# A change to a kernel

A Trainium2 kernel in Tile. Each change is traced through the code before it is run; then its result is given, and at the end why.

## The inputs

From the reference program:

~~~python
D_MODEL = 2048
BATCH = 1
SEQ = 256
DEPTH = 2
HEAD_DIM = 64
RWKV_HEADS = 16
NSA_HEADS = 16
D_RWKV = RWKV_HEADS * HEAD_DIM
D_NSA = NSA_HEADS * HEAD_DIM
D_MIX = D_RWKV + D_NSA
DECAY_LORA = 96
AAA_LORA = 96
MV_LORA = 64
GATE_LORA = 256
GN_EPS = 64e-5
NSA_KV_HEADS = 4
NSA_KV = NSA_KV_HEADS * HEAD_DIM
CMP_BLOCK = 32
CMP_STRIDE = 16
CMP_HIDDEN = 256
SEL_BLOCK = 64
N_SELECT = 8
WINDOW = 512
Q_BLOCK = 128
ROPE_THETA = 10000.0
NEG = -1e30
FORCE = 1e4
D_FF = 4 * D_MODEL
LN_EPS = 1e-5
DN_ALPHA = (2 * DEPTH) ** 0.25
DN_BETA = (8 * DEPTH) ** -0.25
RWKV_COLS = 3 * D_RWKV + DECAY_LORA + AAA_LORA + GATE_LORA
NSA_COLS = D_NSA + 6 * NSA_KV + 3 * NSA_HEADS
IN_COLS = RWKV_COLS + NSA_COLS
kernel_name = "hymba_rwkv7_nsa_deepnorm_adaln"
_drawn_inputs = setup_inputs
def setup_inputs(seed: int = 0) -> dict:
    key = jax.random.key(seed)
    keys = iter(jax.random.split(key, 40))
    nrm = lambda shape, s: jax.random.normal(next(keys), shape, jnp.float32) * s
    unif = lambda shape, lo, hi: jax.random.uniform(next(keys), shape, jnp.float32, lo, hi)
    L, D = DEPTH, D_MODEL
    return {
        "x": nrm((BATCH, SEQ, D), 1.0),
        "c": nrm((BATCH, D), 1.0),
        "w_ada": nrm((L, D, 6 * D), 0.2 * D ** -0.5),
        "b_ada": nrm((L, 6 * D), 0.02),
        "w_in": nrm((L, D, IN_COLS), D ** -0.5),
        "rwkv_mu": unif((L, RWKV_COLS), 0.0, 1.0),
        "rwkv_w0": unif((L, D_RWKV), -6.5, -1.5),
        "rwkv_w2": nrm((L, DECAY_LORA, D_RWKV), 0.5 * DECAY_LORA ** -0.5),
        "rwkv_a0": nrm((L, D_RWKV), 0.1),
        "rwkv_a2": nrm((L, AAA_LORA, D_RWKV), 0.5 * AAA_LORA ** -0.5),
        "rwkv_g2": nrm((L, GATE_LORA, D_RWKV), GATE_LORA ** -0.5),
        "rwkv_k_k": 0.85 + nrm((L, D_RWKV), 0.05),
        "rwkv_k_a": 1.0 + nrm((L, D_RWKV), 0.05),
        "rwkv_r_k": nrm((L, RWKV_HEADS, HEAD_DIM), 0.1),
        "rwkv_lnx_g": 1.0 + nrm((L, D_RWKV), 0.05),
        "rwkv_lnx_b": nrm((L, D_RWKV), 0.02),
        "rwkv_v0": nrm((L - 1, D_RWKV), 0.1),
        "rwkv_v1": nrm((L - 1, D_RWKV, MV_LORA), D_RWKV ** -0.5),
        "rwkv_v2": nrm((L - 1, MV_LORA, D_RWKV), 0.5 * MV_LORA ** -0.5),
        "nsa_cmp_pos": nrm((L, 2, CMP_BLOCK, HEAD_DIM), 0.1),
        "nsa_cmp_w1": nrm((L, 2, CMP_BLOCK * HEAD_DIM, CMP_HIDDEN), (CMP_BLOCK * HEAD_DIM) ** -0.5),
        "nsa_cmp_w2": nrm((L, 2, CMP_HIDDEN, HEAD_DIM), CMP_HIDDEN ** -0.5),
        "w_out": nrm((L, D_MIX, D), DN_BETA * D_MIX ** -0.5),
        "ln1_g": 1.0 + nrm((L, D), 0.05),
        "ln1_b": nrm((L, D), 0.02),
        "mlp_w1": nrm((L, D, D_FF), D ** -0.5),
        "mlp_w2": nrm((L, D_FF, D), DN_BETA * D_FF ** -0.5),
        "ln2_g": 1.0 + nrm((L, D), 0.05),
        "ln2_b": nrm((L, D), 0.02),
    }
def setup_inputs(seed=0):
    import zlib
    import numpy as np
    out = dict(_drawn_inputs(seed))
    spreads = {}
    factors = {'rwkv_w2': 8.0,
     'rwkv_a0': 6.341,
     'rwkv_k_k': 6.233,
     'rwkv_k_a': 5.112,
     'rwkv_lnx_g': 5.844,
     'rwkv_lnx_b': 8.0,
     'rwkv_v0': 8.0,
     'nsa_cmp_pos': 5.565}
    for name, (base, spread) in spreads.items():
        noise = np.random.default_rng([zlib.crc32(name.encode()), seed]).standard_normal(out[name].shape)
        drawn = base * np.exp(spread * noise) if base else spread * noise
        out[name] = __import__('jax').numpy.asarray(drawn.astype(out[name].dtype))
    for name, factor in factors.items():
        out[name] = (out[name] * factor).astype(out[name].dtype)
    return out
~~~

## The kernel

This version passes the check below. Parts that the changes do not touch are left out, as marked.

~~~python
import math
from contextlib import ExitStack, nullcontext
import numpy as np
import concourse.bacc as bacc
import concourse.bass as bass
import concourse.tile as tile
from concourse import mybir
from concourse.bass_utils import run_bass_kernel_spmd
FT = mybir.dt.float32
FR = mybir.dt.float32r
I32 = mybir.dt.int32
AF = mybir.ActivationFunctionType
OP = mybir.AluOpType
PSUM = bass.MemoryType.PSUM
D, T, NL, FF = 2048, 256, 2, 8192
ALPHA = float((2 * NL) ** 0.25)
LN_EPS, GN_EPS = 1e-5, 64e-5
NEG = -1e30
NC_CMP = 15
NS = 20
G1 = 7
LAM = -0.5 * math.exp(-0.5)
KORD = [0, 1, 2, 3, 8, 9, 10, 11, 12, 13, 14, 15, 4, 5, 6, 7]
PAIRS = [(4 * (2 * (j // 4)) + j % 4, 4 * (2 * (j // 4) + 1) + j % 4) for j in range(8)]
VOFF, _o = {}, 0
for _n, _w in (("bada", 96), ("mu", 28), ("w0", 8), ("a0", 8), ("kk", 8), ("ka", 8), ("rk", 8), ("lg", 8), ("lb", 8),
               ("v0", 8), ("l1g", 16), ("l1b", 16), ("l2g", 16), ("l2b", 16)):
    VOFF[_n] = (_o, _w)
    _o += _w
NV = _o
# ... lines 31 to 36 left out
NCST = _o
def constants():
    f = np.float32
    c = np.zeros((128, NCST), f)
    def put(n, v):
        o, w = COFF[n]
        c[:, o:o + w] = v
# ... lines 44 to 57 left out
    put("cos", np.tile(np.cos(ang).T, (4, 1)))
    put("sin", np.tile(np.sin(ang).T, (4, 1)))
# ... lines 60 to 72 left out
    put("o2048", f(1.0 / 2048))
    return c
def lay_out(a):
    f = np.float32
# ... lines 77 to 85 left out
    RW, NB = 3520, 3520 + 1024
# ... lines 87 to 90 left out
    order += list(range(2048, 3072))
    rk = lambda p: list(range(p * 128, p * 128 + 128)) + list(range(1024 + p * 128, 1024 + p * 128 + 128))
    order += [i for p in range(4) for i in rk(p)]
    for i in (0, 1, 2, 4):
        order += list(range(NB + i * 256, NB + i * 256 + 256))
    order += [i for p in range(4, 8) for i in rk(p)]
    order += list(range(NB + 768, NB + 1024)) + list(range(NB + 1280, NB + 1536))
    for j in range(8):
        for h in PAIRS[j]:
            order += list(range(RW + h * 64, RW + h * 64 + 64))
    order = np.array(order)
    assert len(order) == 6144
    w = np.concatenate([a["w_in"], np.zeros((NL, D, 1), f)], 2)[:, :, order]
    def normal(w):
        l, k, n = w.shape
        return w.reshape(l, k // 1024, 8, 128, n // 128, 128).transpose(0, 4, 1, 3, 2, 5).reshape(l, -1, 128, 1024)
    def kout(w, g):
        l, k, n = w.shape
        return w.reshape(l, k // (128 * g), g, 128, n).transpose(0, 1, 3, 2, 4).reshape(l, -1, 128, g * n)
    w0 = w[:1, :, :NS * 128].reshape(1, 8, 2, 128, NS // 4, 2, 256).transpose(0, 1, 4, 3, 5, 2, 6).reshape(1, -1, 128, 1024)
    win = [np.concatenate([w0, normal(w[:1, :, NS * 128:4608])], 1),
# ... lines 112 to 115 left out
    w = a["w_out"][:, np.array(rows)].reshape(NL, 16, 128, D)[:, KORD].reshape(NL, D, D)
    out["wout"] = np.concatenate([np.concatenate([normal(w[:1, :, :1024]), kout(w[1:, :, :1024], 1)], 0), normal(w[..., 1024:])], 1)
    w = a["mlp_w1"]
    out["w1"] = np.concatenate([kout(w[..., :1024], 1), normal(w[..., 1024:])], 1)
    w = a["mlp_w2"]
    out["w2"] = np.concatenate([normal(w[:, g * 2048:(g + 1) * 2048]) for g in range(4)], 1)
    ch = lambda v: v.reshape(NL, -1, 128).transpose(0, 2, 1)
    vec = np.zeros((NL, 128, NV), f)
    def put(n, v, l=slice(None)):
        o, wd = VOFF[n]
        vec[l, :, o:o + wd] = v
    put("bada", ch(a["b_ada"]))
    rcols = np.concatenate([order[:2560], order[3584:4608]])
    mu = np.concatenate([a["rwkv_mu"], np.zeros((NL, 6128 - 3520 + 1), f)], 1)[:, rcols]
    put("mu", ch(mu))
    for n, s in (("w0", "w0"), ("a0", "a0"), ("kk", "k_k"), ("ka", "k_a"), ("rk", "r_k"), ("lg", "lnx_g"), ("lb", "lnx_b")):
        put(n, ch(a["rwkv_" + s].reshape(NL, -1)))
    put("v0", a["rwkv_v0"].reshape(8, 128).T, 1)
    for n, s in (("l1g", "ln1_g"), ("l1b", "ln1_b"), ("l2g", "ln2_g"), ("l2b", "ln2_b")):
        put(n, ch(a[s]))
    out["vec"] = vec
    out["cst"] = constants()
    wa2 = np.stack([a["rwkv_w2"].reshape(NL, 96, 8, 128), a["rwkv_a2"].reshape(NL, 96, 8, 128)], 3)
    out["wa2"] = np.ascontiguousarray(wa2.transpose(0, 2, 1, 3, 4)).reshape(NL, 8, 96, 256)
    out["g2"] = np.ascontiguousarray(a["rwkv_g2"].reshape(NL, 2, 128, 8, 128).transpose(0, 3, 2, 1, 4)).reshape(NL, 8, 128, 256)
    out["v1"] = np.ascontiguousarray(a["rwkv_v1"].reshape(8, 128, 64).transpose(1, 0, 2)).reshape(128, 512)
    out["v2"] = np.ascontiguousarray(a["rwkv_v2"].reshape(64, 1024))
    out["cw1"] = np.ascontiguousarray(a["nsa_cmp_w1"].reshape(NL, 2, 4, 4, 128, 256).transpose(0, 1, 2, 4, 3, 5)).reshape(NL, 2, 4, 128, 1024)
    out["cw2"] = np.ascontiguousarray(a["nsa_cmp_w2"].reshape(NL, 2, 2, 128, 64).transpose(0, 3, 1, 2, 4)).reshape(NL, 128, 256)
    pos = a["nsa_cmp_pos"].reshape(NL, 2, 16, 2, 64).transpose(0, 4, 1, 3, 2).reshape(NL, 64, 64)
    out["pos"] = np.concatenate([pos, pos], 1)
    return {k: np.ascontiguousarray(v, dtype=f) for k, v in out.items()}
def tile_trunk(tc, ap, outT, dbg=None):
    nc = tc.nc
    V, A, G, PE, SY = nc.vector, nc.scalar, nc.gpsimd, nc.tensor, nc.sync
    with ExitStack() as ctx:
        sb = ctx.enter_context(tc.tile_pool(name="sb", bufs=1))
        psp = ctx.enter_context(tc.tile_pool(name="psp", bufs=1, space=PSUM))
        drp = ctx.enter_context(tc.tile_pool(name="drp", bufs=1, space=bass.MemoryType.DRAM))
        BUFS = {"S": 52, "OG": 4, "wf": 5, "wh": 4, "wl": 4, "UR": 8, "TM": 8, "BK": 8, "SV": 2, "QB": 2, "ZV": 2, "Us": 2, "rk": 4, "sh": 2,
                "loa": 1, "loc": 1, "sm": 1, "pc": 2, "tya": 6, "tyc": 6, "tyn": 8,}
        def st(tag, shape, dt=FT, name=None):
            if dbg is not None:
                dbg.setdefault("_sz", {})
                dbg["_sz"][tag] = max(dbg["_sz"].get(tag, 0), int(np.prod(shape[1:])) * 4 * BUFS.get(tag, 1))
            return sb.tile(shape, dt, name=name or tag, tag=tag, bufs=BUFS.get(tag, 1))
        def slab(dt=FT, name="slab"):
            return st("S", [128, T], dt, name)
        def mx(th, shape, name="mx"):
            return psp.tile(shape, FT, name=name, tag="mx" + th, bufs=1 if th in "mn" else 2)
        def accb(shape, name="acc", tag="acc"):
            return psp.tile(shape, FT, name=name, tag=tag, bufs=2)
        def tiny(th, n, dt=FT):
            return st("ty" + th, [128, n], dt)
        cst = st("cst", [128, NCST])
        SY.dma_start(cst, ap["cst"])
        cs = lambda n: cst[:, COFF[n][0]:COFF[n][0] + COFF[n][1]]
        ident = cs("ident")
        Dt = st("Dt", [128, 32, 32])
        G.memset(Dt, 0.0)
        ax_d = drp.tile([128, 16, T], FT, name="ax_d")
        v_d = [drp.tile([128, 8, T], FT, name=f"v_d{l}") for l in range(NL)]
        def mm(o, l, r, start=True, stop=True):
            return PE.matmul(o, l, r, start=start, stop=stop, skip_group_check=True)
        def dump(name, t):
            if dbg and name in dbg:
                SY.dma_start(dbg[name], t)
        def split(hi_src, lo_src=None):
            hi, lo = slab(FR, "hi"), slab(FR, "lo")
            A.copy(hi, hi_src)
            V.tensor_sub(lo, lo_src if lo_src is not None else hi_src, hi.bitcast(FT))
            return hi, lo
        def unit(src):
            wf = st("wf", [128, 1024])
            SY.dma_start(wf, src)
            out = []
            for i in range(2):
                wh, wl = st("wh", [128, 512], FR), st("wl", [128, 512], FR)
                s = slice(i * 512, i * 512 + 512)
                with tc.high_priority(1000000):
                    A.copy(wh, wf[:, s])
                    V.tensor_sub(wl, wf[:, s], wh.bitcast(FT))
                out.append((wh, wl))
            def part(o, n=128):
                s = slice(o % 512, o % 512 + n)
                return out[o // 512][0][:, s], out[o // 512][1][:, s]
            return part
        def mm3(o, w, x, first, last):
            (wh, wl), (xh, xl) = w, x
            mm(o, wh, xh, first, False)
            mm(o, wl, xh, False, False)
            mm(o, wh, xl, False, last)
        fill, done, count = [None], [0], [0]
        def block(src, u0, xs, evict, rot=False, prio=500000):
            bank = accb([128, 2, T])
            acc = bank[:, 0]
            for u in range(2):
                w = unit(src[u0 + u])
                for k in range(8):
                    mm3(acc, w(k * 128), xs[u * 8 + k], u + k == 0, u * 8 + k == 15)
                if fill[0]:
                    fill[0](1)
                count[0] += 1
            with tc.high_priority(prio):
                evict(acc, bank[:, 1]) if rot else evict(acc)
        def kouter(src, u0, xs, evict):
            accs = [accb([128, 2, T], tag=t) for t in ("acc", "acc", "mxc", "mxc")]
            for kt in range(16):
                w = unit(src[u0 + kt])
                for b in range(8):
                    mm3(accs[b // 2][:, b % 2], w(b * 128), xs[kt], kt == 0 and b % 2 == 0, kt == 15)
            with tc.high_priority(500000):
                for b in range(8):
                    evict(b, accs[b // 2][:, b % 2])
        def start(src, hs, ahead, sums):
            lead = (x for g in range(1, 8) for x in ahead(g))
            n, steps, off = 0, 0, 1
            for g in range(8):
                for j, s in enumerate(sums):
                    if j % 2 == 0:
                        w = unit(src[g * len(sums) // 2 + j // 2])
                    bank = accb([128, 2, T], tag=("acc", "mxc", "mxa")[j % 3])
                    for k in range(2):
                        for i in range(2):
                            mm3(bank[:, i], w(j % 2 * 512 + k * 256 + i * 128), hs[2 * g + k], k + i == 0, k == 1)
                            n += 1
                            while steps < off + n // len(sums):
                                next(lead, None)
                                steps += 1
# ... lines 245 to 247 left out
                        else:
                            V.tensor_add(s, s, bank)
        def rsqrt(y, v, t):
            V.tensor_scalar(y.bitcast(I32), v.bitcast(I32), -0.5, 1597463007.0, op0=OP.mult, op1=OP.add)
            for _ in range(3):
                V.tensor_mul(t, y, y)
                V.scalar_tensor_tensor(t, t, -0.5, v, op0=OP.mult, op1=OP.mult)
                V.scalar_tensor_tensor(y, t, 1.5, y, op0=OP.add, op1=OP.mult)
        def head_rsqrt(th, sq, ind, floor):
            tp = mx(th, [128, 2, 2], "tp")
            for i in range(2):
                mm(tp[:, i], sq[:, i * 128:i * 128 + 128], ind)
            v, y, t = tiny(th, 4), tiny(th, 4), tiny(th, 4)
            V.tensor_scalar(v, tp.rearrange("p a b -> p (a b)"), floor, None, op0=OP.max)
            rsqrt(y, v, t)
            ex = st("ex" + th, [128, 4, 64])
            V.tensor_copy(ex, y[:, :, None].to_broadcast([128, 4, 64]))
            b = mx(th, [128, T], "rb")
            for i in range(2):
                PE.transpose(b[:, i * 128:i * 128 + 128], ex[:, 2 * i:2 * i + 2].rearrange("p a b -> p (a b)"), ident)
            return b
        vecs, mods, modh = [], [], st("modh", [128, 96])
        for l in range(NL):
            v = st(f"vec{l}", [128, NV])
            SY.dma_start(v, ap["vec"][l])
            vecs.append(v)
            mods.append((st(f"mod{l}", [128, 96]), modh))
        def vc(l, n, i=None, w=1):
            o, wd = VOFF[n]
            return vecs[l][:, o:o + wd] if i is None else vecs[l][:, o + i:o + i + w]
        def cond_half(h, after):
            cb, th = st("SV", [128, 1024], name="cond"), st("QB", [128, 1024], name="condt")
            src = ap["c"]
            SY.dma_start(cb, bass.AP(tensor=src.tensor, offset=src.offset + h * 1024, ap=[[0, 128], [1, 1024]]))
            A.activation(th, cb, AF.Tanh, scale=0.5)
            with tc.issue_after(after):
                V.scalar_tensor_tensor(cb, th, 1.0, cb, op0=OP.add, op1=OP.mult)
            return cb
        gate = [None]
        def ada(l, b, h, cb):
            wa = st("QB", [128, 1024], name="wa")
            SY.dma_start(wa, ap["wada"][l, b, :, h * 1024:h * 1024 + 1024])
            mod, half = mods[l]
            init = vc(l, "bada", b) if h == 0 else half[:, b:b + 1]
            dst = (half if h == 0 else mod)[:, b:b + 1]
            with tc.issue_after(gate[0]) if gate[0] else nullcontext():
                V.tensor_tensor_reduce(wa, wa, cb, 0.5, init, OP.mult, OP.add, dst)
        MODG = {n: i * 16 for i, n in enumerate(("sh_m", "sc_m", "gt_m", "sh_f", "sc_f", "gt_f"))}
        def md(l, n, i=0, w=16):
            return mods[l][0][:, MODG[n] + i:MODG[n] + i + w]
        cT, cTt = st("cT", [128, 16]), tiny("n", 16)
        SY.dma_start(cT, ap["cT"])
        A.activation(cTt, cT, AF.Tanh, scale=0.5)
        V.scalar_tensor_tensor(cT, cTt, 1.0, cT, op0=OP.add, op1=OP.mult)
        V.tensor_scalar(cT, cT, 0.5, None, op0=OP.mult)
        one_sc = st("osc0", [128, 16])
        hs = []
        def ada_pe(src, u0, dst, bank, tag, n, gs):
            gv = bank([128, 512], "gv")
            for q in range(4):
                ws = []
                for u in range(4 * q // n, 4 * (q + 1) // n):
                    w = st(tag, [128, n, 512], name="wap")
                    part = src[u0 + u * n // 2].rearrange("p (a b) -> p a b", a=2)
                    SY.dma_start(w, part if n == 2 else part[:, u % 2:u % 2 + 1])
                    ws += [w[:, k] for k in range(n)]
                def part_mm(c):
                    kt = 4 * q + c
                    return mm(gv[c * 32:c * 32 + 32], cT[:, kt:kt + 1].to_broadcast([128, 32]), ws[c], q == 0, q == 3).ins
                with tc.issue_after(part_mm(3)), tc.high_priority(3000000):
                    for c in range(3):
                        part_mm(c)
                yield
            w = 512 // len(gs)
            for i, g in enumerate(gs):
                gs[i] = st(g, [128, w], name="gs")
                A.copy(gs[i], gv[:, i * w:i * w + w])
            gt = gv.rearrange("p (a b) -> p a b", a=4)
            for i in range(4):
                PE.transpose(gt[:, i], gs[i * 128 // w][:, i * 128 % w:i * 128 % w + 128], ident)
            V.tensor_reduce(dst, gt[:, :, 0:128:32], axis=mybir.AxisListType.X, op=OP.add)
        def first(g):
            m4 = tiny("n", 4)
            yield from ada_pe(ap["wad0"], 8 * g, m4, lambda *a: mx("nm"[g % 2], *a), "UR", 1, ["QN"])
            xs = []
            for kt in (2 * g, 2 * g + 1):
                xs.append(st("BK", [128, T], name="xin"))
                SY.dma_start(xs[-1], ap["xT"][:, kt])
            with tc.high_priority(2000000):
                operands(g, m4, xs)
        def operands(g, m4, xs):
            ks = slice(2 * g, 2 * g + 2)
            V.tensor_add(md(0, "sh_m")[:, ks], m4[:, 0:2], vc(0, "bada", MODG["sh_m"] + 2 * g, 2))
            V.tensor_add(md(0, "sc_m")[:, ks], m4[:, 2:4], vc(0, "bada", MODG["sc_m"] + 2 * g, 2))
            V.tensor_scalar(one_sc[:, ks], md(0, "sc_m")[:, ks], 1.0, None, op0=OP.add)
            for kt, x in zip((2 * g, 2 * g + 1), xs):
                hi, lo, h = slab(FR, "hhi"), slab(FR, "hlo"), st("sh", [128, T + 1], name="h")
                A.activation(hi, x, AF.Identity, bias=md(0, "sh_m", kt, 1), scale=one_sc[:, kt:kt + 1])
                V.tensor_scalar(h[:, :T], x, one_sc[:, kt:kt + 1], md(0, "sh_m", kt, 1), op0=OP.mult, op1=OP.add)
                V.tensor_sub(lo, h[:, :T], hi.bitcast(FT))
                hs.append((hi, lo))
        for l in range(NL):
            dv = st(f"dv", [128, 28 + 8 * 5], name="dv")
# ... lines 351 to 356 left out
            def shifted(acc, b, dst):
                t = st("sh", [128, T + 1], name="sht")
                G.memset(t[:, 0:1], 0.0)
                A.mul(t[:, 1:T + 1], acc, vc(l, "mu", b))
                V.scalar_tensor_tensor(dst, acc, omu[:, b:b + 1], t[:, 0:T], op0=OP.mult, op1=OP.add)
            lora, vT, rkt = {}, [None] * 8, {}
            def ev0(b, acc):
                t = st(f"lx{b}", [128, T]) if b < 4 else slab(name="vT") if b < 12 else st("rk", [128, T])
                shifted(acc, b, t)
                if b < 4:
                    lora[b] = t
                elif b < 12:
                    vT[b - 4] = t
                else:
                    rkt[b - 12] = t
            if l == 0:
                with tc.manual_schedule(engines={PE.engine}):
                    for _ in first(0):
                        pass
                    sums = [st("TM", [128, 2, T], name="sum") for _ in range(6)]
                    pair = st("SV", [128, 2, 2, T], name="sum")
                    sums += [pair[:, 0], pair[:, 1]] + [st("TM", [128, 2, T], name="sum") for _ in range(2)]
                    start(win, hs, first, sums)
                for b in range(16):
# ... lines 381 to 396 left out
            if l > 0:
                v1 = st("QB", [128, 8, 64], name="v1")
                v2 = st("QB", [64, 1024], name="v2")
                SY.dma_start(v2, ap["v2"])
                SY.dma_start(v1, ap["v1"].rearrange("p (a b) -> p a b", a=8))
# ... lines 402 to 406 left out
                for p in range(8):
                    vf = st("BK", [128, T], name="vf")
                    SY.dma_start(vf, v_d[0][:, p])
                    z = mx("nm"[p % 2], [128, T], "pv2")
# ... lines 411 to 420 left out
            def rwkv_a(pi, p, r, k, H):
                vt = slab(name="vt")
                SY.dma_start(vt, v_d[l][:, pi])
                wa = st("loa", [96, 256], name="wa2")
                SY.dma_start(wa, ap["wa2"][l, pi])
                zw, za = mx("a", [128, T], "zw"), mx("a", [128, T], "za")
                mm(zw, wa[:, 0:128], lora[0][0:96])
                mm(za, wa[:, 128:256], lora[1][0:96])
                th, cum, P = st("a1", [128, T]), st("a2", [128, T]), st("a3", [128, 4, 65])
                Pi = th
# ... lines 431 to 454 left out
                A.copy(bk[64:128, :, 2], bk[64:128, :, 0])
                V.scalar_tensor_tensor(sq, r, vc(l, "rk", pi), kp, op0=OP.mult, op1=OP.mult)
                halves = [(slice(h * 64, h * 64 + 64), slice(64 - h * 64, 128 - h * 64)) for h in range(2)]
                mts = [mx("a", [128, 4, 128], "mt") for h in range(2)]
                for h, (me, ot) in enumerate(halves):
                    ur, tm = st("UR", [128, 4, 128]), st("TM", [128, 4, 128])
                    H["UR"][p][h], H["TM"][p][h] = ur, tm
                    G.memset(tm, 0.0)
                    V.tensor_mul(ur[me, :, 0:64], c4(kkn)[me], P[me, :, 0:64])
                    V.tensor_mul(ur[me, :, 64:128], c4(r)[me], P[me, :, 1:65])
                for c in range(4):
                    for h, (me, ot) in enumerate(halves):
                        mm(mts[h][:, c], bk[me, c, h:h + 2].rearrange("p a b -> p (a b)"), H["UR"][p][h][me, c])
                for h, (me, ot) in enumerate(halves):
                    ur, tm, mt = H["UR"][p][h], H["TM"][p][h], mts[h]
                    rm = cs("rmask")
                    V.tensor_mul(ur[ot], mt[ot], rm[ot, None, :].to_broadcast([64, 4, 128]))
# ... lines 472 to 478 left out
                    for c in range(4):
                        PE.transpose(tp[:, c], bk[me, c, h:h + 2].rearrange("p a b -> p (a b)"), ident[me, me])
                    bt = st("BK", [128, 4, 64])
                    H["BK"][p][h] = bt
                    A.copy(bt, tp)
                vp = mx("a", [64, 4, 2, 64], "vp")
                for c in range(4):
                    mm(vp[:, c].rearrange("p a b -> p (a b)"), vt[:, c * 64:c * 64 + 64], cs("cent"))
                A.copy(H["SV"][0][64:128, p], vp[:, :, 0])
                A.copy(H["SV"][1][0:64, p], vp[:, :, 1])
                bp = mx("a", [128, T], "bonus")
                mm(bp, cs("bones"), sq)
                V.tensor_mul(vt, bp, vt)
                H["bv"][p] = vt
            def rwkv_b(H):
                Mu, Tt = st("QB", [128, 32, 32], name="Mu"), st("QB", [128, 32, 32], name="Tt")
                V.transpose(Mu.rearrange("p a b -> p (a b)"), Dt.rearrange("p a b -> p (a b)"))
                G.memset(Tt, 0.0)
                G.memset(Tt.rearrange("p a b -> p (a b)")[:, 0:1024:33], 1.0)
                tmp = st("Sc", [128, 256], name="fs")
                for j in range(31):
# ... lines 500 to 503 left out
                    V.tensor_sub(Tt[:, j + 1:32, 0:w], Tt[:, j + 1:32, 0:w], x)
                O1 = st("QB", [128, 32, 32], name="O1")
                V.transpose(O1.rearrange("p u t -> p t u"), Tt)
                for h in range(2):
                    for q in range(2):
                        r0 = h * 64 + q * 32
                        for p in range(4):
                            (A.copy if q == 0 else V.tensor_copy)(H["TM"][p][h][r0:r0 + 32, :, q * 32:q * 32 + 32],
                                                                 O1[r0:r0 + 32, p * 4:p * 4 + 4])
                O2 = st("QB", [128, 32, 32], name="O2")
                V.transpose(O2.rearrange("p u c -> p c u"), Tt.rearrange("p i c -> p c i"))
                for h in range(2):
                    q0, q1 = h * 64, h * 64 + 32
                    hp = mx("c", [128, 4, 4, 32], "hp")
                    for p in range(4):
                        for c in range(4):
                            mm(hp[q1:q1 + 32, p, c], H["TM"][p][h][q0:q0 + 32, c, 32:64], O2[q0:q0 + 32, p * 4 + c])
                    hsb = st("QB", [128, 4, 4, 32], name="hsb")
                    A.copy(hsb[q1:q1 + 32], hp[q1:q1 + 32])
                    xp = mx("c", [128, 4, 4, 32], "xp")
                    for p in range(4):
                        for c in range(4):
                            mm(xp[q0:q0 + 32, p, c], hsb[q1:q1 + 32, p, c], H["TM"][p][h][q1:q1 + 32, c, 32:64])
                    for p in range(4):
                        A.mul(H["TM"][p][h][q0:q0 + 32, :, 32:64], xp[q0:q0 + 32, p], -1.0)
            def rwkv_c(H):
                SV = H["SV"]
                og = H["og"] = [st("OG", [128, T], name="og") for _ in range(4)]
                Sc = st("Sc", [128, 4, 64])
                G.memset(Sc, 0.0)
                for h in range(2):
                    G.memset(SV[h][h * 64:h * 64 + 64, :, 0], 0.0)
                for c in range(4):
                    up = mx("c", [128, 4, 64], "up")
                    for p in range(4):
                        for h in range(2):
                            mm(up[h * 64:h * 64 + 64, p], H["UR"][p][h][:, c, 0:64], SV[h][:, p, c])
                    us = st("Us", [128, 4, 64])
                    A.copy(us, up)
                    zp = mx("c", [128, 4, 64], "zp")
                    for p in range(4):
                        for h in range(2):
                            mm(zp[h * 64:h * 64 + 64, p], H["TM"][p][h][:, c, 0:64], us[:, p])
                    ZV = [st(f"ZV", [128, 4, 64]) for _ in range(2)]
                    for h in range(2):
                        me, ot = slice(h * 64, h * 64 + 64), slice(64 - h * 64, 128 - h * 64)
                        G.tensor_copy(ZV[h][ot], SV[h][ot, :, c])
                        if h == 0:
                            A.mul(ZV[h][me], zp[me], -1.0)
                        else:
                            V.tensor_scalar(ZV[h][me], zp[me], -1.0, None, op0=OP.mult)
                    if c < 3:
                        sp = mx("c", [128, 4, 64], "sp")
                        for p in range(4):
                            for h in range(2):
                                mm(sp[h * 64:h * 64 + 64, p], H["BK"][p][h][:, c], ZV[h][:, p])
                        t = st("Us", [128, 4, 64], name="snew")
                        V.tensor_add(t, sp, Sc)
# ... lines 562 to 601 left out
            def half_in(half):
                H = {"UR": [[None] * 2 for _ in range(4)], "TM": [[None] * 2 for _ in range(4)], "BK": [[None] * 2 for _ in range(4)],
# ... lines 604 to 615 left out
            def half_out(half, H):
                rwkv_b(H)
                rwkv_c(H)
                rwkv_out(H, half)
            def mid_ada(g):
                m4 = st("m4", [128, 4])
                if g < G1:
                    yield from ada_pe(ap["wad1"], 8 * g, m4, lambda *a: mx("m", *a), "wf", 2, ["S", "S"])
                else:
                    yield from ada_pe(ap["wad1"], 8 * g, m4, lambda *a: mx("c", *a), "UR", 1, ["QN"])
                o = 32 + 4 * g
                V.tensor_add(mods[0][0][:, o:o + 4], m4, vc(0, "bada", o, 4))
            ada_gen = (x for g in range(12 if l == 0 else 0) for x in mid_ada(g))
            def extra(n):
                for _ in range(n):
                    next(ada_gen, None)
                    done[0] += 1
            def spread(n):
                want[0] += 4 * G1 / (72 - 2 * NS)
                while done[0] < min(int(want[0]), 4 * G1):
                    extra(1)
# ... lines 637 to 639 left out
            def rope(acc, rp, dst):
                x = st("n1", [128, T], name="rx")
                A.copy(x, acc)
                mm(rp, cs("rot"), x, False, True)
                V.tensor_mul(x, x, cs("cos"))
                s = st("n2", [128, T], name="rsn")
                V.tensor_mul(s, rp, cs("sin"))
                V.tensor_add(dst, x, s)
# ... lines 648 to 662 left out
            def compress_in(kv):
                kcp = st("QN", [128, 16, 4, 16], name="kcp")
                G.memset(kcp[:, :, :, NC_CMP:16], 0.0)
                for g in range(4):
                    rows = slice((g % 2) * 64, (g % 2) * 64 + 64)
                    for jj in range(2):
                        src = cin[kv][g // 2]
                        s = bass.AP(tensor=src.tensor, offset=src[rows, jj:jj + 1].offset, ap=[[src.ap[0][0], 64], [2, 16], [16, NC_CMP]])
                        V.tensor_add(kcp[jj * 64:jj * 64 + 64, :, g, 0:NC_CMP], s, pos[rows, kv, jj, :, None].to_broadcast([64, 16, NC_CMP]))
                return kcp
            def compress(kv, kcp):
                hid = mx("n", [128, 256], "hid")
                for q in range(4):
                    w = st("wf", [128, 4, 256], name="cw1")
                    SY.dma_start(w, ap["cw1"][l, kv, q].rearrange("p (a b) -> p a b", a=4))
                    for j in range(4):
# ... lines 679 to 724 left out
            for q in range(8):
                w = unit(win[u + q])
                for k in range(2):
                    xh, xl = hs[2 * q + k]
                    wh, wl = w(k * 512, 512)
                    for i in range(2):
                        c = slice(i * 128, i * 128 + 128)
                        mm(va[i], xh[:, c], wh, q + k == 0, False)
                        mm(va[i], xl[:, c], wh, False, False)
                        mm(va[i], xh[:, c], wl, False, q + k == 8)
            u += 8
            Vt = []
            for i in range(2):
                Vt.append([slab(name="Vt") for _ in range(2)])
                for a in range(2):
                    A.copy(Vt[i][a], va[i][:, a * T:a * T + T])
            last_ins, last_max = [None], [None]
            def attend(j, q):
# ... lines 743 to 767 left out
                o = mx("n", [128, T], "ot")
                mm(o, vcb[:, gp], cts, True, False)
                am = cs("amask")
                rows = [slice(h * 64, h * 64 + 64) for h in range(2)]
                for br in range(2):
# ... lines 773 to 775 left out
                    if last_max[0]:
                        tc.add_manual_dep(ins, last_max[0].name, mybir.DependencyInfo(mybir.DependencyClass.Sync, mybir.DependencyReason.DATA), reason="pair")
# ... lines 778 to 781 left out
                    P = st("a9" if br else "sm", [128, 2, 384], name="P")
# ... lines 783 to 795 left out
                    for i in range(2):
# ... lines 797 to 802 left out
                        last_ins[0] = (A.copy if i == 0 else V.tensor_copy)(pts, pt).ins
                        out = lambda h: mm(o[rows[h], 128 * i:T], Vt[i][br][:, gp * 128 + h * 64:gp * 128 + h * 64 + 64], pts[:, h], False, i == 1)
                        with tc.issue_after(out(0).ins), tc.high_priority(3000000):
                            out(1)
                mix[8 + j] = q
                A.copy(q, o)
            for j in range(8):
                q = st("rk" if j < 4 else "S", [128, T], name="q")
                block(win, u, hs, lambda acc, rp: rope(acc, rp, q), True)
                u += 2
# ... lines 813 to 815 left out
            mix = [split(mix[j]) for j in KORD]
            cc = [cond_half(h, last_ins[0]) for h in range(2)]
            assert u == 96
            if dbg:
# ... lines 820 to 823 left out
            def norm_start():
                return {"t": [], "s0": None, "sd": None, "sq": None}
            def add_sq(N, d):
                if N["sq"] is None:
                    N["sq"] = st("a3", [128, T], name="sq")
                    A.activation(N["sq"], d, AF.Square)
                else:
                    x = st("a7", [128, T], name="d2")
                    A.activation(x, d, AF.Square)
                    V.tensor_add(N["sq"], N["sq"], x)
            def norm_add(N, t):
                m = len(N["t"])
                N["t"].append(t)
                if m == 1:
                    N["s0"] = st("a1", [128, T], name="s0")
                    V.tensor_add(N["s0"], N["t"][0], t)
                elif 1 < m < 8:
                    V.tensor_add(N["s0"], N["s0"], t)
                if m == 7:
                    mp = mx("n", [128, T], "m0p")
                    mm(mp, cs("o1024").to_broadcast([128, 128]), N["s0"])
                    N["m0"] = st("a2", [128, T], name="m0")
                    A.copy(N["m0"], mp)
                    for x in N["t"]:
                        V.tensor_sub(x, x, N["m0"])
                        add_sq(N, x)
                elif m >= 8:
                    V.tensor_sub(t, t, N["m0"])
                    if m == 8:
                        N["sd"] = st("a5", [128, T], name="sd")
                        V.tensor_copy(N["sd"], t)
                    elif m < 15:
                        V.tensor_add(N["sd"], N["sd"], t)
                    if m < 15:
                        add_sq(N, t)
                if m == 14:
                    tp = N["tp"] = mx("n", [128, 2, 2], "ltp")
                    for a, x in enumerate((N["sd"], N["sq"])):
                        for i in range(2):
                            mm(tp[:, a, i:i + 1], x[:, i * 128:i * 128 + 128], cs("o2048"), a + i == 0, False)
            def keep_warm(ins, n):
                idle = mx("c", [128, T], "idle")
                with tc.issue_after(ins):
                    for _ in range(n):
                        mm(idle, ident, cst[:, 0:T])
            def norm_end(N, emit, last=False):
                with tc.high_priority(3000000):
                    tp = N["tp"]
                    sq = st("a7", [128, T], name="d2")
                    A.activation(sq, N["t"][15], AF.Square)
                    for a, x in enumerate((N["t"][15], sq)):
                        for i in range(2):
                            ins = mm(tp[:, a, i:i + 1], x[:, i * 128:i * 128 + 128], cs("o2048"), False, a + i == 2).ins
                    if not last:
                        keep_warm(ins, 4)
                    dm, v, t, ab = (tiny("n", n) for n in (2, 2, 2, 4))
                    A.activation(t, tp[:, 0], AF.Square)
                    V.tensor_copy(dm, tp[:, 0])
                    V.scalar_tensor_tensor(v, tp[:, 1], LN_EPS, t, op0=OP.add, op1=OP.subtract)
                    rsqrt(ab[:, 0:2], v, t)
                    V.tensor_mul(ab[:, 2:4], ab[:, 0:2], dm)
                    AB = mx("m", [128, 2, 2, 128], "AB")
                    for a in range(2):
                        for i in range(2):
                            ins = PE.transpose(AB[:, a, i], ab[:, 2 * a + i:2 * a + i + 1].to_broadcast([128, 128]), ident).ins
                    if not last:
                        keep_warm(ins, 3)
                fl = lambda x: x.rearrange("p a b -> p (a b)")
                A_, B_ = fl(AB[:, 0]), fl(AB[:, 1])
                if last:
                    cp = st("SV", [128, 2, T], name="ABs")
                    A.copy(cp.rearrange("p a b -> p (a b)"), AB.rearrange("p a i b -> p (a i b)"))
                with tc.manual_schedule(engines={A.engine}) if last else nullcontext():
                    for m in range(16):
                        d = N["t"][m]
                        if last and m % 3 == 2:
                            G.tensor_mul(d, d, cp[:, 0])
                            G.tensor_sub(d, d, cp[:, 1])
                        else:
                            V.tensor_mul(d, d, A_)
                            V.tensor_sub(d, d, B_)
                        emit(m, d)
            def affine(n, g, b, sc, sh):
                dvv = st("dv", [128, 4, 16], name=n)
                o = tiny("n", 16)
                V.tensor_scalar(o, sc, 1.0, None, op0=OP.add)
                V.tensor_mul(dvv[:, 0], g, o)
                V.tensor_mul(dvv[:, 1], b, o)
                V.tensor_add(dvv[:, 1], dvv[:, 1], sh)
                V.tensor_scalar(dvv[:, 2], g, ALPHA, None, op0=OP.mult)
                V.tensor_scalar(dvv[:, 3], b, ALPHA, None, op0=OP.mult)
                return dvv
            def modulated(m, xn, dv4, hs):
                hi, lo, h = slab(FR, "hhi"), slab(FR, "hlo"), st("sh", [128, T + 1], name="h")
                A.activation(hi, xn, AF.Identity, bias=dv4[:, 1, m:m + 1], scale=dv4[:, 0, m:m + 1])
                V.tensor_scalar(h[:, :T], xn, dv4[:, 0, m:m + 1], dv4[:, 1, m:m + 1], op0=OP.mult, op1=OP.add)
                hs.append((hi, lo))
                return V.tensor_sub(lo, h[:, :T], hi.bitcast(FT))
            ada_todo = [(0, b) for b in range(80, 96)] + [(1, b) for b in range(76)] if l == 0 else [(1, b) for b in range(76, 96)]
            quota = [0.0, len(ada_todo) / 121 if l == 0 else 0.2]
            def some_ada(n):
                quota[0] += n * quota[1]
                while quota[0] >= 1:
                    quota[0] -= 1
                    if ada_todo:
                        al, b = ada_todo.pop(0)
                        for h in range(2):
                            ada(al, b, h, cc[h])
            og1 = st("og1", [128, 16])
            V.tensor_scalar(og1, md(l, "gt_m"), 1.0, None, op0=OP.add)
            N = norm_start()
            res = [st("UR", [128, 2, T], name="res") for _ in range(8)]
            def ev_out(m, acc):
                x = st("BK", [128, T], name="axr")
                if l == 0:
                    SY.dma_start(x, ap["xT"][:, m])
                    A.mul(x, x, ALPHA)
                else:
                    SY.dma_start(x, ax_d[:, m])
                t = res[m // 2][:, m % 2]
                V.scalar_tensor_tensor(t, acc, og1[:, m:m + 1], x, op0=OP.mult, op1=OP.add)
                norm_add(N, t)
            if l > 0:
                some_ada(20)
            dv4 = affine("aff1", vc(l, "l1g"), vc(l, "l1b"), md(l, "sc_f"), md(l, "sh_f"))
            wout = ap["wout"][l]
            if l > 0:
                kouter(wout, 0, mix, ev_out)
            for m in range(8 if l > 0 else 0, 16):
                block(wout, 2 * m, mix, lambda acc: ev_out(m, acc), prio=3000000 if m == 15 else 500000)
                if l == 0 and m < 6:
                    some_ada(1)
            hs = []
            def emit1(m, xn):
                gate[0] = modulated(m, xn, dv4, hs).ins
                A.activation(xn, xn, AF.Identity, bias=dv4[:, 3, m:m + 1], scale=dv4[:, 2, m:m + 1])
            norm_end(N, emit1)
            if dbg and f"h{l}" in dbg:
                for m in range(16):
                    SY.dma_start(dbg[f"h{l}"][:, m], hs[m][0].bitcast(FT))
            y = [st("TM", [128, 2, T], name="y") for _ in range(8)]
            og2 = st("og2", [128, 16])
            N = norm_start()
            w1, w2 = ap["w1"][l], ap["w2"][l]
            for g in range(4):
                if g == 3 and l == 0:
                    dv4 = affine("aff2", vc(l, "l2g"), vc(l, "l2b"), md(1, "sc_m"), md(1, "sh_m"))
                hid = [None] * 16
                def ev_hid(b, acc):
                    hi, lo = (st("BK" if b < 4 else "OG" if b < 6 else "rk" if b < 8 else "S", [128, T], FR, n) for n in ("hi", "lo"))
                    t = st(("n1", "n2", "a6", "c6")[b % 4], [128, T], name="relu2")
                    A.activation(t, acc, AF.Relu)
                    A.activation(hi, t, AF.Square)
                    A.activation(t, t, AF.Square)
                    gate[0] = V.tensor_sub(lo, t, hi.bitcast(FT)).ins
                    hid[b] = (hi, lo)
                for b in range(16):
                    if g == 0 and b < 8:
                        if b == 0:
                            kouter(w1, 0, hs, ev_hid)
                        continue
                    block(w1, 2 * (g * 16 + b), hs, lambda acc: ev_hid(b, acc))
                    some_ada(1)
                for m in range(16):
                    yt = y[m // 2][:, m % 2]
                    def ev_y(acc):
                        if g == 0:
                            A.copy(yt, acc)
                        elif g < 3:
                            gate[0] = V.tensor_add(yt, yt, acc).ins
                        else:
                            gate[0] = V.tensor_add(yt, yt, acc).ins
                            if m == 0:
                                V.tensor_scalar(og2, md(l, "gt_f"), 1.0, None, op0=OP.add)
                            t = res[m // 2][:, m % 2]
                            V.scalar_tensor_tensor(t, yt, og2[:, m:m + 1], t, op0=OP.mult, op1=OP.add)
                            norm_add(N, t)
                    block(w2, g * 32 + 2 * m, hid, ev_y, prio=3000000 if g * 16 + m == 63 else 500000)
                    some_ada(1)
            some_ada(1000)
            if l == 0:
                hs = []
                def emit2(m, xn):
                    modulated(m, xn, dv4, hs)
                    A.activation(xn, xn, AF.Identity, bias=dv4[:, 3, m:m + 1], scale=dv4[:, 2, m:m + 1])
                    SY.dma_start(ax_d[:, m], xn)
                norm_end(N, emit2)
            else:
                def emit3(m, xn):
                    A.activation(xn, xn, AF.Identity, bias=vc(l, "l2b", m), scale=vc(l, "l2g", m))
                    SY.dma_start(outT[:, m], xn)
                norm_end(N, emit3, True)
def kernel(**inputs):
    arrays = lay_out(inputs)
    nc = bacc.Bacc("TRN2", target_bir_lowering=False, num_devices=1)
    aps = {n: nc.dram_tensor("in_" + n, a.shape, FT, kind="ExternalInput").ap() for n, a in arrays.items()}
    outT = nc.dram_tensor("outT", (128, 16, T), FT, kind="ExternalOutput").ap()
    with tile.TileContext(nc) as tc:
        tile_trunk(tc, aps, outT)
    r = run_bass_kernel_spmd(nc, [{"in_" + n: a for n, a in arrays.items()}], core_ids=[0])
    o = np.asarray(r.results[0]["outT"])
    return np.ascontiguousarray(o.transpose(1, 0, 2).reshape(D, T).T)[None]
~~~

## The check

Each version is built for the chip and then run in the instruction-level simulator with its race detector on. The run must end, and the outputs must be finite and agree with the reference within bounds. A version can fail by a data race, a semaphore race, a deadlock, NaN or inf, wrong values, a read of memory that it has not written, or a refusal by the build. The simulator fills memory that was never written with NaN and refuses most reads of bytes that still belong to an earlier tile. Tile gives a tile its slot at its first write; tiles of one tag take their slots in the order in which the code first writes them, while other ready work may be reordered; a deadlock over slots is found when the kernel is built. The race detector takes semaphore waits and drains, with what follows from them, as order. Queue order serves between TensorE's matmuls and transposes, except in the row-tile case below; on another engine it does not order a compute instruction's write after an earlier compute instruction's read, whatever the distance. It also counts as data races, when nothing orders them, two engines on one PSUM bank and 32-partition quadrant, reads included; two matmuls from different row tiles of one tiling mode into one bank and quadrant; and two Pool instructions in which different Q7 cores both read or both write the same 16 partitions, the cores being counted from each operand's start partition. A wait on an engine's compute instruction covers its earlier compute instructions. Most reads of SBUF or PSUM bytes last written under another tensor's name are refused, padding included.

## Change 1, to the kernel above

~~~diff
--- before.py
+++ after.py
@@ -152,7 +152,7 @@
         sb = ctx.enter_context(tc.tile_pool(name="sb", bufs=1))
         psp = ctx.enter_context(tc.tile_pool(name="psp", bufs=1, space=PSUM))
         drp = ctx.enter_context(tc.tile_pool(name="drp", bufs=1, space=bass.MemoryType.DRAM))
-        BUFS = {"S": 52, "OG": 4, "wf": 5, "wh": 4, "wl": 4, "UR": 8, "TM": 8, "BK": 8, "SV": 2, "QB": 2, "ZV": 2, "Us": 2, "rk": 4, "sh": 2,
+        BUFS = {"S": 52, "OG": 4, "wf": 5, "wh": 4, "wl": 4, "UR": 8, "TM": 8, "BK": 8, "SV": 2, "QB": 5, "ZV": 2, "Us": 2, "rk": 4, "sh": 2,
                 "loa": 1, "loc": 1, "sm": 1, "pc": 2, "tya": 6, "tyc": 6, "tyn": 8,}
         def st(tag, shape, dt=FT, name=None):
             if dbg is not None:
@@ -284,9 +284,11 @@
                 V.scalar_tensor_tensor(cb, th, 1.0, cb, op0=OP.add, op1=OP.mult)
             return cb
         gate = [None]
-        def ada(l, b, h, cb):
+        def ada_load(l, b, h):
             wa = st("QB", [128, 1024], name="wa")
             SY.dma_start(wa, ap["wada"][l, b, :, h * 1024:h * 1024 + 1024])
+            return l, b, h, wa
+        def ada_sum(l, b, h, wa, cb):
             mod, half = mods[l]
             init = vc(l, "bada", b) if h == 0 else half[:, b:b + 1]
             dst = (half if h == 0 else mod)[:, b:b + 1]
@@ -920,15 +922,18 @@
                 hs.append((hi, lo))
                 return V.tensor_sub(lo, h[:, :T], hi.bitcast(FT))
             ada_todo = [(0, b) for b in range(80, 96)] + [(1, b) for b in range(76)] if l == 0 else [(1, b) for b in range(76, 96)]
-            quota = [0.0, len(ada_todo) / 121 if l == 0 else 0.2]
-            def some_ada(n):
+            ada_todo = [(al, b, h) for al, b in ada_todo for h in range(2)]
+            quota = [0.0, len(ada_todo) / 118 if l == 0 else 0.4]
+            landed = []
+            def some_ada(n, lag=3):
                 quota[0] += n * quota[1]
-                while quota[0] >= 1:
+                while quota[0] >= 1 and (ada_todo or len(landed) > lag):
                     quota[0] -= 1
                     if ada_todo:
-                        al, b = ada_todo.pop(0)
-                        for h in range(2):
-                            ada(al, b, h, cc[h])
+                        landed.append(ada_load(*ada_todo.pop(0)))
+                    if len(landed) > lag:
+                        w = landed.pop(0)
+                        ada_sum(*w, cc[w[2]])
             og1 = st("og1", [128, 16])
             V.tensor_scalar(og1, md(l, "gt_m"), 1.0, None, op0=OP.add)
             N = norm_start()
@@ -944,7 +949,7 @@
                 V.scalar_tensor_tensor(t, acc, og1[:, m:m + 1], x, op0=OP.mult, op1=OP.add)
                 norm_add(N, t)
             if l > 0:
-                some_ada(20)
+                some_ada(20, 0)
             dv4 = affine("aff1", vc(l, "l1g"), vc(l, "l1b"), md(l, "sc_f"), md(l, "sh_f"))
             wout = ap["wout"][l]
             if l > 0:
@@ -1000,7 +1005,7 @@
                             norm_add(N, t)
                     block(w2, g * 32 + 2 * m, hid, ev_y, prio=3000000 if g * 16 + m == 63 else 500000)
                     some_ada(1)
-            some_ada(1000)
+            some_ada(1000, 0)
             if l == 0:
                 hs = []
                 def emit2(m, xn):
@@ -1015,7 +1020,7 @@
                 norm_end(N, emit3, True)
 def kernel(**inputs):
     arrays = lay_out(inputs)
-    nc = bacc.Bacc("TRN2", target_bir_lowering=False, num_devices=1)
+    nc = bacc.Bacc("TRN2", target_bir_lowering=False, num_devices=1, dynamic_dma_scratch_size=1024)
     aps = {n: nc.dram_tensor("in_" + n, a.shape, FT, kind="ExternalInput").ap() for n, a in arrays.items()}
     outT = nc.dram_tensor("outT", (128, 16, T), FT, kind="ExternalOutput").ap()
     with tile.TileContext(nc) as tc:
~~~

### Trace

1. Hunks in order.
 - `BUFS`: tag `"QB"` goes from 2 to 5 slots of [128, 1024] fp32, 4096 bytes per partition each.
 - `ada` splits. `ada_load` allocates `wa` in QB and issues the DMA; `ada_sum` does the `tensor_tensor_reduce` into `half` (`modh`) or `mod`.
 - `ada_todo` becomes a list of (layer, column, half). The quota is `len/118` at l=0 and 0.4 at l=1. A `landed` list and a `lag` of 3 are added.
 - `some_ada(20)` becomes `some_ada(20, 0)`.
 - `some_ada(1000)` becomes `some_ada(1000, 0)`.
 - `Bacc` gets `dynamic_dma_scratch_size=1024`.

2. Space. QB grows by 3 * 4096 = 12288 bytes per partition. The Trainium skill puts the scratch for software-generated descriptors at 16 KiB per partition. If the new argument sets it to 1024 bytes, 15360 bytes come free, which is more than 12288. The full total cannot be formed, since some tags are in left-out lines. The net growth is negative by 3072 bytes, so no refusal for space follows.

3. Does any DMA need that scratch? Every printed DMA is `SY.dma_start`. The Trainium skill says that DMAs issued from SP use the hardware generator, and only Pool-issued ones use the SBUF rings. The printed Pool work is `memset`, `tensor_copy`, `tensor_mul` and `tensor_sub`. No printed line needs the rings.

4. QB slots: can the held loads deadlock? In `some_ada` with lag 3, one load is appended and then, with 4 entries in `landed`, the oldest is summed. At most 4 `wa` tiles are open and there are 5 slots. The fifth load reuses slot 0 of the rotation, whose sum was already issued earlier in the code. `condt` takes a QB tile in `cond_half` before these and is read only by the gated multiply there. At l=0 `landed` is drained by `some_ada(1000, 0)` before `v1`, `v2`, `Mu`, `Tt` and others of layer 1 need QB. No cycle appears.

5. Order of halves. The h=0 sum writes `half[:, b]`; the h=1 sum reads `half[:, b:b+1]` as its initial value. `landed` is first in, first out, and the todo list has h=0 just before h=1, so the write is traced first. Both are on VectorE; the Trainium skill warns that its drain does not make a read-after-write safe, but Tile traces the dependency and emits the wait. `cc[w[2]]` selects the condition half h, matching the `h * 1024` slice. Operands remain in SBUF with the same shapes as before.

6. Layer 0 counts. `ada_todo` has 16 + 76 = 92 columns, so 184 entries; the quota per call is 184/118 = 1.559. Calls: 6 in the `block(wout...)` loop (`m < 6`), 8 for g=0 w1 (b = 8..15), 16 for each w2 and 16 for w1 of g = 1, 2, 3. On entry to g=3 the calls are 6 + 8 + 16 + 32 + 32 = 94, quota 146.5, so 146 loads and 143 sums.
 `affine("aff2", ...)` reads columns 0..31 of layer 1: entries up to 32 + 64 = 96. These are summed. `og2` reads columns 80..95 of layer 0: the first 32 entries, summed much earlier. Layer 0 closes.

7. End of layer 0. `some_ada(1000, 0)` adds about 1559 to the quota, and the loop condition `ada_todo or len(landed) > 0` continues until both are empty. So `mod1` columns 0..75 are complete before layer 1, including `gt_m` (32..47) and `sh_f` (48..63).

8. Layer 1 start. `ada_todo` holds columns 76..95, 40 entries. `some_ada(20, 0)` gives 20 * 0.4 = 8 trips; each loads one and sums one. These are columns 76, 77, 78, 79, both halves. `affine("aff1", ...)` then reads `sc_f` = 64..79, all written. This closes. 32 entries remain, columns 80..95.

9. Layer 1 MLP with lag 3. The question is whether all of columns 80..95 are summed before `og2` reads them.
 - First trips: loads (80,0), (80,1), (81,0) give `landed` of length 3, no sum. The fourth load (81,1) makes length 4 and sums (80,0).
 - Middle: load number n sums entry n - 3.
 - Last: load 32, which is (95,1), sums entry 29, which is (94,0). `landed` is now [(94,1), (95,0), (95,1)].
 - Next call: `while quota[0] >= 1 and (ada_todo or len(landed) > lag)`: `ada_todo` is empty and 3 > 3 is false. The loop does not run again at lag 3, whatever the quota.

10. When is the reader reached? Calls before the `ev_y` of g=3, m=0 are 8 + 16 + 32 + 32 + 16 = 104, quota 41.6, over the 32 needed, so the list is empty and exactly the three entries above are pending. There, `V.tensor_scalar(og2, md(l, "gt_f"), 1.0, None, op0=OP.add)` reads 16 columns, 80..95. The h=1 sum is the only one that writes `mod`; `dst` for h=0 is `half`. So `mod1` columns 94 and 95 need (94,1) and (95,1), and neither has been issued. They come only in `some_ada(1000, 0)`, after the whole g loop. Tile follows the traced order of conflicting accesses, so that later write is placed behind this read, not in front.

11. Does anything else write `mod1` columns 94 and 95? `operands` and `mid_ada` write `mods[0]` only. `ada_sum` is the only printed writer of layer 1's `mod`, and the layer-0 list stops at column 75. The tag `mod1` has one tile, so no other tile's content lies there. The bytes were never written. In the former code both halves were summed in one trip, and 104 * 0.2 = 20.8 trips covered the 16 columns; that margin no longer helps, since the lag is not drained.

12. Consequence. If the read itself is let through, `og2` columns 14 and 15 are computed from NaN fill. For m = 14 and 15, `V.scalar_tensor_tensor(t, yt, og2[:, m:m + 1], t, ...)` would carry it into the last normalisation and every output channel.

13. Weighing. Space, scratch, slots, half order and layer 0 close. The fault is certain on every schedule: in layer 1 the read of `gt_f` precedes the sums of its last two columns, and it touches SBUF that no instruction has written. The forecast is a failure as a read of never-written memory, with NaN in the outputs as its visible form if the read itself is let through.

Verdict before the run: it reads memory that it has not written, or goes out of bounds (chance of passing: 3 in 100).

### Result

The version read memory that it had not written, or went out of bounds.

~~~text
RuntimeError: Attempt to read data for sbuf tensor mod1_76 (id: 12) accessed memory that's partially uninitialized
~~~

## Trying a fix

Steps 9 to 11 already found this. The tensor `mod1` is layer 1's modulation tile; the `og2` read meets columns 94 and 95 unwritten, hence "partially uninitialized". The suffix 76 and id 12 are not columns. The repair lets `some_ada` sum `landed` once `ada_todo` is empty.

~~~diff
--- before.py
+++ after.py
@@ -928,9 +928,9 @@
             def some_ada(n, lag=3):
                 quota[0] += n * quota[1]
-                while quota[0] >= 1 and (ada_todo or len(landed) > lag):
+                while quota[0] >= 1 and (ada_todo or landed):
                     quota[0] -= 1
                     if ada_todo:
                         landed.append(ada_load(*ada_todo.pop(0)))
-                    if len(landed) > lag:
+                    if len(landed) > lag or not ada_todo:
                         w = landed.pop(0)
                         ada_sum(*w, cc[w[2]])
~~~

After the eight trips before `aff1`, 32 entries need 32 loading trips and three draining ones, 35 in all. The 104 calls before `og2` allow 41, so columns 94 and 95 are summed first. At most four loads still stay open against five QB slots, halves keep their order, and layer 0 only drains its tail earlier. The remaining risk is a second fault hidden behind the stopped run, in the slots or in the left-out lines. Chance of passing: 93 in 100.

The patched version passed the check.

The run confirms that no printed reader meets an unsummed column and that slots and space hold in the simulator; the patched version was not run on a chip. The patch is a cure and adds no order beyond need. It keeps five slots and the lag while loads remain, and gives up only holding the last three entries until `some_ada(1000, 0)`. That "76 and id 12 are not columns" is a reading the run does not test.

## Why change 1 failed

The deciding rule comes from the code: only the h = 1 `ada_sum` writes a column of layer 1's `mod`, and a lag that outlives its list leaves sums that no quota can release. Tile keeps the traced order of conflicting accesses, and the flush after the g loop writes columns that the read touches, so it stays behind the read. Before the change both halves were summed in one trip, and 104 * 0.2 = 20.8 trips covered 16 columns.

A chip would be harmed (not run): by the code, `og2` for m = 14 and 15 would come from leftover bytes, and the last normalisation spreads the error.

The trace in hindsight. Steps 9 and 10 decided it, and their counts hold. The message names no columns; it fits step 11's unwritten ones.

Step 4 is false in "The fifth load reuses slot 0 of the rotation": with `"QB": 5`, five consecutive loads take five slots, and the sixth is the first to reuse the first one's. Its conclusion stands, since at most 4 `wa` are open.

Step 2 guessed what `dynamic_dma_scratch_size=1024` frees, and steps 2 and 3 could not see the left-out lines. The patched version keeps the 5 slots and that argument, so it settles the doubts on space, scratch and slot deadlock for the simulator check. No second fault showed.

To carry over. When a change splits load from use and holds a fixed number of items back, check at each reader of the results whether the held items are drained before it, not only whether the call quota covers the loads.
